# A change to a kernel

A Trainium2 kernel in raw Bass. Each change is traced through the code before it is run; then its result is given, and at the end why.

## The inputs

From the reference program:

~~~python
D_MODEL = 1024
BATCH = 1
SEQ = 512
DEPTH = 2
N_MIXERS = 2
N_RET_LAYERS = (DEPTH + 1) // 2
N_GDN_LAYERS = DEPTH // 2
RET_HEADS = 4
RET_QK_DIM = D_MODEL // RET_HEADS
RET_V_DIM = 2 * D_MODEL // RET_HEADS
RET_QK_W = RET_HEADS * RET_QK_DIM
RET_V_W = RET_HEADS * RET_V_DIM
RET_IN_W = 2 * RET_QK_W + 2 * RET_V_W
RET_CHUNK = 128
ROPE_BASE = 10000.0
GDN_HEADS = 8
GDN_K_DIM = D_MODEL // GDN_HEADS
GDN_V_DIM = D_MODEL // GDN_HEADS
GDN_QK_W = GDN_HEADS * GDN_K_DIM
GDN_V_W = GDN_HEADS * GDN_V_DIM
GDN_CONV_CH = 2 * GDN_QK_W + GDN_V_W
GDN_IN_W = GDN_CONV_CH + GDN_V_W + 2 * GDN_HEADS
GDN_CHUNK = 64
CONV_WIDTH = 4
D_FF = 4 * D_MODEL
EPS = 1e-6
kernel_name = "hybrid_retention_gated_deltanet_trunk"
_drawn_inputs = setup_inputs
def setup_inputs(seed: int = 0) -> dict:
    key = jax.random.key(seed)
    ks = jax.random.split(key, 16)
    nr, nd = N_RET_LAYERS, N_GDN_LAYERS
    nrm = jax.random.normal
    x = nrm(ks[0], (BATCH, SEQ, D_MODEL), jnp.float32)
    norm_gains = 1.0 + 0.02 * nrm(ks[1], (DEPTH, 4, D_MODEL), jnp.float32)
    ret_w_in = nrm(ks[2], (nr, D_MODEL, RET_IN_W), jnp.float32) * D_MODEL ** -0.5
    ret_gn_gain = 1.0 + 0.02 * nrm(ks[3], (nr, RET_V_W), jnp.float32)
    ret_w_out = nrm(ks[4], (nr, RET_V_W, D_MODEL), jnp.float32) * RET_V_W ** -0.5
    gdn_w_in = nrm(ks[5], (nd, D_MODEL, GDN_IN_W), jnp.float32) * D_MODEL ** -0.5
    gdn_conv_w = nrm(ks[6], (nd, CONV_WIDTH, GDN_CONV_CH), jnp.float32) * CONV_WIDTH ** -0.5
    gdn_a_log = jnp.log(jax.random.uniform(ks[7], (nd, GDN_HEADS), jnp.float32, 1.0, 16.0))
    dt = jnp.exp(jax.random.uniform(ks[8], (nd, GDN_HEADS), jnp.float32,
                                    float(np.log(1e-3)), float(np.log(1e-1))))
    gdn_dt_bias = dt + jnp.log(-jnp.expm1(-dt))
    gdn_norm_gain = 1.0 + 0.02 * nrm(ks[9], (nd, GDN_V_DIM), jnp.float32)
    gdn_w_out = nrm(ks[10], (nd, GDN_V_W, D_MODEL), jnp.float32) * GDN_V_W ** -0.5
    mlp_w_up = nrm(ks[11], (DEPTH, D_MODEL, D_FF), jnp.float32) * D_MODEL ** -0.5
    mlp_w_down = nrm(ks[12], (DEPTH, D_FF, D_MODEL), jnp.float32) * D_FF ** -0.5
    return {"x": x, "norm_gains": norm_gains,
            "ret_w_in": ret_w_in, "ret_gn_gain": ret_gn_gain, "ret_w_out": ret_w_out,
            "gdn_w_in": gdn_w_in, "gdn_conv_w": gdn_conv_w, "gdn_a_log": gdn_a_log,
            "gdn_dt_bias": gdn_dt_bias, "gdn_norm_gain": gdn_norm_gain, "gdn_w_out": gdn_w_out,
            "mlp_w_up": mlp_w_up, "mlp_w_down": mlp_w_down}
def setup_inputs(seed=0):
    import zlib
    import numpy as np
    out = dict(_drawn_inputs(seed))
    spreads = {}
    factors = {}
    for name, (base, spread) in spreads.items():
        noise = np.random.default_rng([zlib.crc32(name.encode()), seed]).standard_normal(out[name].shape)
        drawn = base * np.exp(spread * noise) if base else spread * noise
        out[name] = __import__('jax').numpy.asarray(drawn.astype(out[name].dtype))
    for name, factor in factors.items():
        out[name] = (out[name] * factor).astype(out[name].dtype)
    return out
~~~

## The kernel

This version passes the check below. Parts that the changes do not touch are left out, as marked.

~~~python
from contextlib import ExitStack
import numpy as np
import concourse.bass as bass
from concourse import mybir
F32 = mybir.dt.float32
F32R = mybir.dt.float32r
U8 = mybir.dt.uint8
BF16 = mybir.dt.bfloat16
ALU = mybir.AluOpType
ACT = mybir.ActivationFunctionType
AX = mybir.AxisListType
P = 128
D = 1024
T = 512
KT = D // P
TT = T // P
# ... lines 17 to 22 left out
CONV = 4
UNITS = GH * TT
BLOCK = 32
CK = 4
GC = 512
# ... lines 28 to 61 left out
def hybrid_trunk(nc, x, norm_gains, ret_w_in, ret_gn_gain, ret_w_out, gdn_w_in, gdn_conv_w, gdn_a_log,
# ... lines 63 to 65 left out
    KB = 1024
# ... lines 67 to 69 left out
    dump = plan.tile("dump", [P, D], BF16, dump_at)
    stat = plan.tile("stat", [P, 12, TT], F32)
    plan.at = (plan.at + 511) // 512 * 512
    resid_at = plan.place(16 * KB)
    resid = plan.tile("resid", [P, TT, D], F32, resid_at)
    kept = [nc.dram_tensor(f"kept{n}", (P, TT, D), F32, kind="Internal").ap() for n in range(2)]
    act_at = plan.place(32 * KB)
    act_hi = plan.tile("act_hi", [P, KT, T], F32R, act_at)
    act_lo = plan.tile("act_lo", [P, KT, T], F32R, act_at + 16 * KB)
# ... lines 79 to 82 left out
    gains = plan.tile("gains", [P, 2, D], F32, gains_at)
    SS_MIX, ROOT_MIX, SS_RES, ROOT_RES, NEWTON, RSTD_MIX, RSTD_RES, EPS_COL, SS_HALF, HALF_EPS = \
        0, 1, 2, 3, 4, 7, 8, 9, 10, 11
    eps = stat[:, EPS_COL, 0:1]
    big_at = plan.place(0)
    def big(name, shape, dtype, kb):
        made = plan.tile(name, shape, dtype, big_at + int(kb * KB))
        size = int(np.prod(shape[1:])) * {U8: 1, BF16: 2}.get(dtype, 4)
        assert big_at + int(kb * KB) + size <= nc.sbuf_usable_end
        return made
    normed = big("normed", [P, 2, D], F32, 64)
    mix = big("mix", [P, TT, D], F32, 80)
# ... lines 95 to 101 stand in the diff
    v_tm = big("v_tm", [P, 2, TT, D], F32, 32)
    gate = big("gate", [P, 2, TT, D], F32, 64)
    act_raw = big("act_raw", [P, 4, CK, 2 * P], F32, 32)
# ... lines 105 to 110 left out
    halves = [[(slice(0, CK), slice(0, 2 * P)), (slice(CK, KT), slice(0, 2 * P))],
              [(slice(0, CK), slice(2 * P, T)), (slice(CK, KT), slice(2 * P, T))]]
    s_parts = {which: [plan.tile(f"act_sum{which}{n}", [P, CK, 2 * P], F32R, at + 4 * n * KB)[:, :, :] for n in range(2)]
               for which, at in ((S1, resid_at), (S2, resid_at + 8 * KB), (N4, big_at + 8 * KB))}
    for which, (m, k) in ((A11, (0, 0)), (A12, (0, 1)), (S3, (1, 0)), (A22, (1, 1))):
        ks, ts = halves[m][k]
        s_parts[which] = [act_hi[:, ks, ts], act_lo[:, ks, ts]]
# ... lines 118 to 134 left out
    PLAIN_AT = [((0, 32), (24, 56)), ((0, 8), (32, 40))]
# ... lines 136 to 139 left out
    plain_hi = [[big(f"plain_hi{a}{b}", [P, 4, T], F32R, PLAIN_AT[a][b][0]) for b in range(2)] for a in range(2)]
    plain_lo = [[big(f"plain_lo{a}{b}", [P, 4, T], F32R, PLAIN_AT[a][b][1]) for b in range(2)] for a in range(2)]
# ... lines 142 to 146 left out
    t_hi = [plan.tile(f"t_hi{n}", [P, 2, GC], F32R, resid_at + 8 * n * KB) for n in range(2)]
    t_lo = [plan.tile(f"t_lo{n}", [P, 2, GC], F32R, resid_at + (8 * n + 4) * KB) for n in range(2)]
    side_hi = [big(f"side_hi{n}", [P, CK, GC], F32R, 8 * n) for n in range(4)]
# ... lines 150 to 155 stand in the diff
    gv = big("gv", [P, GH, T], F32, 16)
    gq = big("gq", [P, GH, T], F32, 32)
    gz = big("gz", [P, 2, TT, GC], F32, 48)
# ... lines 159 to 165 left out
    go_hi = big("go_hi", [P, KT, T], F32R, 0)
    go_lo = big("go_lo", [P, KT, T], F32R, 32)
    ba_hi = big("ba_hi", [P, KT, P], F32R, 32)
    ba_lo = big("ba_lo", [P, KT, P], F32R, 36)
# ... lines 170 to 193 left out
    tall = lambda b: b[:, :].rearrange("p (k t) -> p k t", k=4)
# ... lines 195 to 205 left out
    MLP = [take_mlp()]
    GDN_K, GDN_V, GDN_Q, GDN_Z, GDN_OUT = (take(2, 2) for _ in range(5))
# ... lines 208 to 210 left out
    NEXT_GROUP = [0, MLP[0][0][0], GDN_K[0], MLP[1][0][0], count[0]]
    GAIN_ROWS = [(None, (0, 0)), ((0, 1), (0, 2)), ((0, 3), (1, 0)), ((1, 1), (1, 2)), ((1, 3), None)]
    GAINS_LANDED = [16, 48, 80, 112, 128]
    with ExitStack() as ctx:
        banks = ctx.enter_context(nc.psum_tensor("banks", [P, 8, T], F32))
        bank = [banks[:, n, :] for n in range(8)]
        sems = {}
        def sem(name):
            if name not in sems:
                sems[name] = ctx.enter_context(nc.semaphore(name))
            return sems[name]
# ... lines 222 to 247 left out
        def vg_cols(u, which):
            first = 2 * D + u * D + GC * (which in (B12, B22))
            return slice(first, first + GC)
# ... lines 251 to 255 left out
            return bank[n if n < 4 else 4 + n % 4]
        def turned(b, m, k):
# ... lines 258 to 266 stand in the diff
                self.eng, self.sem, self.n = eng, sem(name), 0
            def link(self, ins):
                self.n += 1
                ins.then_inc(self.sem, 1)
                self.eng.wait_ge(self.sem, self.n)
# ... lines 272 to 275 left out
        bank_full = sem("bank_full")
        emptied = sem("emptied")
        block = ctx.enter_context(nc.Block())
        @block.sync
        def _(sp):
# ... lines 281 to 284 left out
            def stream_vg():
# ... lines 286 to 302 left out
                sp.dma_start(q_kept, qk_t[:, 4:KT, :]).then_inc(sem("kept"), 16)
# ... lines 304 to 326 left out
                sp.dma_start(resid[:, :, :], x[0].rearrange("(m p) d -> p m d", p=P)).then_inc(sem("resid_back"), 16)
# ... lines 328 to 332 left out
                sp.dma_start(qk_t[:, 4:KT, :], q_kept).then_inc(sem("vg_back"), 16)
# ... lines 334 to 339 left out
            def stream(start, groups, w, chunks, col0=0):
                c0 = start[1]
                rows = w.rearrange("(k p) n -> p k n", p=P)
                def load(g, j, cols):
                    if c0 or not isinstance(g, int):
                        sp.wait_ge(w_ready, g * (2 * chunks) + 2 * (c0 + j - 1))
# ... lines 346 to 353 stand in the diff
                    sp.dma_start(gains[:, 1, :], norm_gains[0, 0, :].partition_broadcast(P))\
                        .then_inc(sem("gains_landed"), 16)
                    for m in (2, 3):
                        sp.dma_start(resid[:, m, :], x[0, m * P:(m + 1) * P, :]).then_inc(sem(f"x_landed{m}"), 16)
# ... lines 358 to 363 left out
                with sp.Fori(0 if c0 else 2, groups) as g:
                    cols = bass.ds(sp.snap(g * GC + col0), GC)
                    for j in range(chunks):
                        load(g, j, cols)
            def stream_mlp(layer):
# ... lines 369 to 396 left out
                sp.dma_start(kept[layer], resid[:, :, :]).then_inc(sem("kept"), 16)
# ... lines 398 to 407 left out
                sp.dma_start(resid[:, :, :], kept[layer]).then_inc(sem("resid_back"), 16)
# ... lines 409 to 411 left out
            sp.dma_start(ba_raw[:, :, :], gdn_w_in[0].rearrange("(k p) n -> p k n", p=P)[:, :, 4 * D:GDN_IN])\
                .then_inc(sem("ba_landed"), 16)
            stream_mlp(0)
            for start, first in ((GDN_K, D), (GDN_V, 2 * D), (GDN_Q, 0), (GDN_Z, 3 * D)):
                stream(start, 2, gdn_w_in[0], 2, first)
            stream(GDN_OUT, 2, gdn_w_out[0], 2)
            stream_mlp(1)
# ... lines 419 to 427 stand in the diff
                for half in range(2):
                    pool.wait_ge(w_high, before + (half + 1))
                    for n in range(pieces):
                        k = half * CK // 2 + n
                        kt = slice(k, k + CK // 2 // pieces)
                        done = nc.gpsimd.tensor_tensor(LO[slot][:, kt, :], RAW[raw][:, kt, :],
                                                       HI[slot][:, kt, :].bitcast(F32), ALU.subtract)
# ... lines 435 to 445 left out
            def norm_share(b):
                for m in range(2):
                    pool.wait_ge(sem("residual_done"), TT * (b - 1) + m + 1)
# ... lines 449 to 458 left out
            pool.memset(ones_row[0:1, :], 1.0).then_inc(sem("warm_cleared"), 1)
# ... lines 460 to 477 left out
            pool.wait_ge(bank_full, 4 * GDN_K[0])
# ... lines 479 to 494 left out
            pool.wait_ge(bank_full, 4 * GDN_OUT[0])
# ... lines 496 to 510 left out
            pool.wait_ge(emptied, 4 * GDN_OUT[0])
# ... lines 512 to 534 left out
        def _(pe):
            def three(dst, sta_hi, sta_lo, mov_hi, mov_lo, first, last, adds=False):
                pe.matmul(dst, sta_hi, mov_hi, start=first, stop=False, skip_group_check=adds)
                pe.matmul(dst, sta_hi, mov_lo, start=False, stop=False, skip_group_check=adds)
                return pe.matmul(dst, sta_lo, mov_hi, start=False, stop=last, skip_group_check=adds)
            def part(c, j, parity, chunks, m, features_out, a_hi, a_lo, tokens=slice(0, T), fresh=False, slot=None,
                     within=None):
                hi, lo = HI[j % 2 if slot is None else slot], LO[j % 2 if slot is None else slot]
                mm = slice(m * P, (m + 1) * P)
# ... lines 544 to 574 left out
                    pe.wait_ge(sem("normed"), TT * b + m + 1)
# ... lines 576 to 579 left out
                    pe.wait_ge(sem("act_low"), 2 * (TT * b + m))
# ... lines 581 to 626 left out
            def half_products(u):
                for p in range(7):
# ... lines 629 to 634 left out
                    for half in range(2):
                        pe.wait_ge(sem("t_ready"), 2 * q + half + 1)
                        for r in range(2):
# ... lines 638 to 648 left out
                            mm = slice(r * P, (r + 1) * P)
# ... lines 650 to 657 left out
            def warm_up(n):
                for _ in range(n):
                    pe.matmul(bank[3][:, :], warm[:, 0:P], warm[:, P:P + T], start=True, stop=True)
# ... lines 661 to 664 left out
                        pe.wait_ge(sem("act_high") if acts is act_hi else sem("act_low"), 3 + j)
# ... lines 666 to 682 left out
            def begin(b, between=None, within=None):
# ... lines 684 to 701 left out
                    pe.wait_ge(sem("act_low"), 2 * (TT * b + 2))
# ... lines 703 to 712 left out
                pe.wait_ge(sem("act_low"), 2 * TT * (b + 1))
                if between:
                    between()
                for g in range(2):
                    for j in range(2):
                        for m in range(4):
                            done = part(c + 2 * g, j, g, 2, m, True, act_hi, act_lo, late, slot=slots[2 * g + j])
                            if j:
                                done.then_inc(bank_full, 1)
# ... lines 722 to 725 left out
            def rest(start, n):
                g0, c0, _ = start
                for i in range(2, n):
                    pe.wait_ge(emptied, 4 * (g0 + i - 1))
                    group(c0 + 2 * i, i % 2, 2, True, act_hi, act_lo)
            def retention():
                pe.wait_ge(sem("w_out"), 6 * VG)
                pe.wait_ge(sem("x_out"), 8 * (VG - 1))
                pe.wait_ge(sem("roped"), KT)
# ... lines 735 to 776 left out
            def first_ret_out():
                turns = {(0, 0): (6, 8), (0, 2): (8, 12), (1, 0): (12, 16)}
                for j in range(4):
                    for m in range(TT):
                        pe.wait_ge(sem("y_low"), TT * j + m + 1)
                        done = part(RET_OUT[1], j, 0, 4, m, False, y_hi, y_lo, fresh=m == 0)
                        if j == 3:
                            done.then_inc(bank_full, 1)
# ... lines 785 to 788 left out
            def mlp(layer):
                (g0, c0, u0), (g1, c1, _) = MLP[layer]
                base = 4 + HID_OPS * layer
                def product(u, p):
# ... lines 793 to 800 left out
                    for r in range(2):
                        if u or p > 1:
                            pe.wait_ge(out, (8 if chained == "x" else 6) * VG + 2 * (n - 1) + r + 1)
                        else:
                            pe.wait_ge(emptied, 4 * g0 + first + r + 1)
                        mm = slice(r * P, (r + 1) * P)
                        for kt in range(2):
                            done = three(bank[first + r][:, :], s_hi[:, kt, mm], s_lo[:, kt, mm],
# ... lines 809 to 811 left out
                def up_part(v, s):
                    j, m = s // 4, s % 4
                    if j == 0:
                        pe.wait_ge(emptied, 4 * (g0 + v - 1) + m + 1)
                    done = part(c0 + 2 * v, j, 1, 2, m, True, act_hi, act_lo, fresh=m == 0)
                    if j:
# ... lines 818 to 823 stand in the diff
                        if fresh and kt % (CK // 2) == 0:
                            pe.wait_ge(w_ready, 2 * (c1 + 2 * p + j) + 1 + kt // (CK // 2))
# ... lines 826 to 829 left out
                        mm = slice(m * P, (m + 1) * P)
                        done = three(bank[4 * p + m][:, :], plain_hi[layer][j][:, kt, mm], plain_lo[layer][j][:, kt, mm],
                                     HI[slot][:, kt, :], LO[slot][:, kt, :], j == 0 and kt == 0, j == 1 and kt == CK - 1)
                    if j:
                        done.then_inc(bank_full, 1)
# ... lines 835 to 844 left out
                for j in range(2):
                    for m in range(TT):
# ... lines 847 to 854 stand in the diff
                        turn_tile(2, 0)
                    last_part(1, m, j, m == 0, (lambda: turn_tile(2, 1)) if (m, j) == (3, 1) else None)
            def unit(t, u):
                return t[:, u // TT, u % TT * P:(u % TT + 1) * P]
            def drained(gi, m):
# ... lines 860 to 867 left out
                if gi == 5:
                    pe.wait_ge(sem("kq_squared"), GH + 4 + m + 1)
                    if m == 0:
                        pe.wait_ge(emptied, 4 * GDN_Z[0])
# ... lines 872 to 875 left out
            def turn_k(first):
                pe.wait_ge(emptied, 4 * GDN_V[0])
# ... lines 878 to 884 left out
            def turn_q(first):
                pe.wait_ge(emptied, 4 * GDN_Z[0])
# ... lines 887 to 891 left out
            def turn_v(first):
                pe.wait_ge(emptied, 4 * (GDN_Q[0] + 1))
# ... lines 894 to 910 left out
            def q_products(first, last):
                for h in range(first, last):
                    if h >= 6:
                        pe.wait_ge(sem("unit_scaled"), h - 3)
                    elif h >= 2:
                        pe.wait_ge(emptied, 4 * (GDN_OUT[0] - 1) + h - 1)
                    products(h, Q_BANK[h], gq).then_inc(sem("unit_prods"), 1)
            def triangles(first):
# ... lines 919 to 921 left out
                for i in range(2):
                    if first % 4 == 0:
                        pe.wait_ge(emptied, 4 * (g - 1) + 2 * i + 2)
# ... lines 925 to 959 left out
            def delta_rule():
# ... lines 961 to 1034 left out
                def cols(r):
# ... lines 1036 to 1109 left out
            def first_gdn_out():
                c = GDN_OUT[1]
                for m, j in ((0, 0), (1, 0), (2, 0), (0, 1), (3, 0), (1, 1), (2, 1), (3, 1)):
# ... lines 1113 to 1117 left out
                    done = part(c, j, 0, 2, m, False, go_hi, go_lo, fresh=m == 0)
                    if j:
                        done.then_inc(bank_full, 1)
# ... lines 1121 to 1133 stand in the diff
            for u in range(VG):
                half_products(u)
            retention()
# ... lines 1137 to 1145 left out
        def _(act):
            chain = Chain(act, "act_step")
            def high(raw, slot=None):
# ... lines 1149 to 1152 left out
            def split_half(c, slot, half):
                act.wait_ge(w_landed[c % 2], 16 * (c // 2))
                kt = slice(half * CK // 2, (half + 1) * CK // 2)
                act.activation(HI[slot][:, kt, :], w_raw[:, c % 2, kt, :], ACT.Copy).then_inc(w_high, 1)
# ... lines 1157 to 1162 left out
            def splits(start, i, chunks, first=1, last=None):
                g0, c0, u0 = start
                for j in range(first, (last or chunks) + 1):
                    act.wait_ge(w_landed[j % 2], i * (8 * chunks) + 16 * ((c0 + j) // 2))
                    if j == 1:
                        if g0 or not isinstance(i, int) or i:
                            act.wait_ge(bank_full, i * 4 + 4 * g0)
# ... lines 1170 to 1172 left out
            def empty(start, i, p, m, dst, func=ACT.Copy):
                act.wait_ge(bank_full, i * 4 + (4 * start[0] + m + 1))
                act.activation(dst, bank[4 * p + m][:, :], func).then_inc(emptied, 1)
# ... lines 1176 to 1180 left out
            def root(m, ss, to, bias, done):
                act.activation(stat[:, to, m:m + 1], stat[:, ss, m:m + 1], ACT.Sqrt, scale=1.0 / D, bias=bias)\
                    .then_inc(sem(done), 1)
            def sum_squares(src, m, where):
                chain.link(act.activation(dump[:, 0:src.shape[-1]], src, ACT.Square, accum_out=stat[:, where, m:m + 1]))
# ... lines 1186 to 1190 left out
            def half_squares(b, first=0, last=TT):
                for m in range(first, last):
                    act.wait_ge(emptied, 4 * (NEXT_GROUP[b] - 2) + m + 1)
# ... lines 1194 to 1196 left out
            def mix_root(b, m):
                if b == 0:
                    return
                if b % 2:
                    act.wait_ge(bank_full, 4 * (NEXT_GROUP[b] - 1) + m + 1)
# ... lines 1202 to 1204 left out
                else:
                    act.wait_ge(emptied, 4 * (NEXT_GROUP[b] - 1) + m + 1)
                    sum_squares(mix[:, m, GC:2 * GC], m, SS_MIX)
                act.wait_ge(sem("half_eps_made"), TT * b)
                root(m, SS_MIX, ROOT_MIX, stat[:, HALF_EPS, m:m + 1], "mix_rooted")
            def resid_root(b, m):
                if b:
                    act.wait_ge(sem("residual_done"), TT * (b - 1) + m + 1)
                else:
                    act.wait_ge(sem(f"x_landed{m}"), 32 if m < 2 else 16)
                sum_squares(resid[:, m, :], m, SS_RES)
                root(m, SS_RES, ROOT_RES, eps, "resid_rooted")
            def norm_share(b, m):
                act.wait_ge(sem("share_gained"), 2 * (b - 1) + m + 1)
                act.wait_ge(sem("rstd_made"), TT * b + m + 1)
                share = normed[:, m, GC:2 * GC]
                act.activation(share, share, ACT.Copy, scale=stat[:, RSTD_RES, m:m + 1])\
# ... lines 1222 to 1238 stand in the diff
            def head_splits(b, first, last):
                c = FIRST_CHUNK[b]
                for j in range(first, last):
# ... lines 1242 to 1246 left out
            def norms_of_last_mlp(ready):
# ... lines 1248 to 1260 left out
                act.wait_ge(bank_full, 4 * NEXT_GROUP[3])
# ... lines 1262 to 1269 left out
            def norms_of_delta(ready):
# ... lines 1271 to 1289 left out
                act.wait_ge(bank_full, 4 * NEXT_GROUP[2])
# ... lines 1291 to 1329 left out
            for m in range(2):
                act.dma_start(resid[:, m, GC:D], x[0, m * P:(m + 1) * P, GC:D]).then_inc(sem(f"x_landed{m}"), 16)
# ... lines 1332 to 1336 left out
            act.wait_ge(sem("normed"), TT)
# ... lines 1338 to 1360 left out
            def product_out(u, p):
                for r in range(2):
# ... lines 1363 to 1367 left out
                    else:
                        done = act.activation(vg_out(u, p, r), bank[vg_bank(u, p) + r][:, :], ACT.Copy,
                                              scale=-1.0 if p == 2 else 1.0)
# ... lines 1371 to 1453 left out
            def mlp(layer):
# ... lines 1455 to 1465 left out
                def hid_high(v, which):
# ... lines 1467 to 1475 left out
                    src = s3_made[:, :, :] if which == S3 else cells(relu, which)
# ... lines 1477 to 1482 left out
                def t_high(u, p):
# ... lines 1484 to 1494 left out
                    act.activation(t_hi[q % 2][:, :, :], raw[which][:, :, :], ACT.Copy).then_inc(sem("t_high"), 1)
# ... lines 1496 to 1501 left out
                def split_up(v, j):
                    c = c0 + 2 * v + j
                    act.wait_ge(w_landed[c % 2], 16 * (c // 2))
                    if v == 2:
                        act.wait_ge(bank_full, 4 * (g0 + 1)) if j else act.wait_ge(chunk_used, u0 + 1)
                    elif j:
                        act.wait_ge(bank_full, 4 * (g0 + v))
# ... lines 1509 to 1511 left out
                def split(v, j, between=None):
                    slot = split_up(v, j)
                    for half in range(2):
                        kt = slice(half * CK // 2, (half + 1) * CK // 2)
                        act.activation(HI[slot][:, kt, :], w_raw[:, slot, kt, :], ACT.Copy).then_inc(w_high, 1)
# ... lines 1517 to 1587 left out
                plain_high(PARTS - 1, 3)
                split(PARTS + 1, 0)
                half_squares(2 * layer + 2, 0, 3)
# ... lines 1591 to 1598 stand in the diff
            act.dma_start(conv_rows[:, :], gdn_conv_w[0].rearrange("j (k p) -> (j k) p", p=P))\
                .then_inc(sem("conv_rows_landed"), 16)
            act.dma_start(z_gain[:, :], gdn_norm_gain[0].partition_broadcast(P)).then_inc(sem("rows_landed"), 16)
# ... lines 1602 to 1605 left out
            act.activation(ba_hi[:, :, 0:2 * GH], ba_raw[:, :, :], ACT.Copy).then_inc(sem("ba_high"), 1)
            act.wait_ge(sem("ba_full"), 1)
            for half in range(2):
                act.activation(ba_t[:, 2 * half * P:2 * (half + 1) * P], bank[4 + half][:, 2 * P:T], ACT.Copy)\
                    .then_inc(sem("ba_out"), 1)
            order = [(GDN_K, gk, KT), (GDN_V, gv, 2 * KT), (GDN_Q, gq, 0)]
            def begin_taps(gi, m):
                start, dest, tile0 = order[gi // 2]
                p = gi % 2
                act.wait_ge(bank_full, 4 * (start[0] + p) + m + 1)
                act.activation(dest[:, 4 * p + m, :], bank[4 * p + m][:, :], ACT.Copy,
                               scale=conv_w[:, CONV - 1, tile0 + 4 * p + m:tile0 + 4 * p + m + 1])\
                    .then_inc(sem("taps_begun"), 1)
            def silu(gi):
                for m in range(4):
                    act.wait_ge(emptied, 4 * (order[gi // 2][0][0] + gi % 2) + m + 1)
# ... lines 1622 to 1655 left out
            for gi in range(8):
# ... lines 1657 to 1661 left out
                elif gi == 0:
# ... lines 1663 to 1667 left out
                    act.activation(conv_w[:, :, :].rearrange("p j k -> p (j k)"), bank[5][:, 2 * P:2 * P + rows],
                                   ACT.Copy).then_inc(sem("small_out"), 1)
                    act.wait_ge(sem("small_out"), 3)
                if gi == 1:
                    for m in range(4):
                        begin_taps(gi, m)
                    act.wait_ge(bank_full, 4 * GDN_K[0] + 8)
# ... lines 1675 to 1688 left out
                if gi == 2:
                    act.wait_ge(sem("g_summed"), 1)
                    act.activation(g_rows[:, :], bank[7][0:UNITS, P:2 * P], ACT.Copy).then_inc(sem("g_rows_out"), 1)
# ... lines 1692 to 1784 left out
            def scaled_heads(dst, b, q, n, column, done):
                for r in range(4):
                    h = 4 * q + r
                    u = h * TT + n
                    last = act.activation(dst[:, h, :], bank[b][:, r * P:(r + 1) * P], ACT.Copy,
                                          scale=col[:, column, u:u + 1])
# ... lines 1791 to 1814 left out
        def _(dve):
# ... lines 1816 to 1829 left out
            def col_of(n, m):
                return stat[:, n, m:m + 1]
            def first_half(b, more):
                g0 = NEXT_GROUP[b] - 2
                dve.wait_ge(sem("gains_landed"), GAINS_LANDED[b])
                dve.wait_ge(emptied, 4 * g0)
                def gained(m):
                    dve.wait_ge(sem("half_squared"), TT * (b - 1) + m + 1)
                    dve.tensor_scalar(col_of(HALF_EPS, m), col_of(SS_HALF, m), 1.0 / D, EPS, ALU.mult, ALU.add)\
                        .then_inc(sem("half_eps_made"), 1)
                    dve.tensor_tensor(mix[:, m, 0:GC], mix[:, m, 0:GC], gains[:, 0, 0:GC], ALU.mult)\
                        .then_inc(sem("half_gained"), 1)
# ... lines 1842 to 1847 left out
            def take_out(b, p, m, more):
                dve.wait_ge(bank_full, 4 * (NEXT_GROUP[b] - 2 + p) + m + 1)
                dst = mix[:, m, p * GC:(p + 1) * GC]
                if p and not more:
                    dve.wait_ge(sem("bank_squared"), TT * (b // 2) + m + 1)
                    dve.tensor_tensor(dst, bank[4 + m][:, :], gains[:, 0, GC:2 * GC], ALU.mult).then_inc(emptied, 1)
                elif more:
                    dve.tensor_tensor(dst, dst, bank[4 * p + m][:, :], ALU.add).then_inc(emptied, 1)
                else:
                    dve.tensor_copy(dst, bank[4 * p + m][:, :]).then_inc(emptied, 1)
            def mix_rstd(b, m):
                dve.wait_ge(sem("mix_rooted"), TT * (b - 1) + m + 1)
                link(inv_root(col_of(SS_MIX, m), col_of(ROOT_MIX, m), lambda n: col_of(NEWTON + n, m),
                              col_of(RSTD_MIX, m), 1.0 / D, col_of(HALF_EPS, m)))
            def add_mix(b, m):
                dve.wait_ge(sem("half_gained"), TT * b)
                high = slice(GC, 2 * GC)
                dve.wait_ge(emptied, 4 * (NEXT_GROUP[b] - 1) + m + 1)
                if b % 2 == 0:
                    link(dve.tensor_tensor(mix[:, m, high], mix[:, m, high], gains[:, 0, high], ALU.mult))
                dve.scalar_tensor_tensor(resid[:, m, :], mix[:, m, :], col_of(RSTD_MIX, m), resid[:, m, :],
                                         ALU.mult, ALU.add).then_inc(sem("residual_done"), 1)
            def norm_tile(b, m):
                if b:
                    dve.wait_ge(sem("residual_done"), TT * (b - 1) + m + 1)
                dve.wait_ge(sem("resid_rooted"), TT * b + m + 1)
                inv_root(col_of(SS_RES, m), col_of(ROOT_RES, m), lambda n: col_of(NEWTON + n, m),
                         col_of(RSTD_RES, m), 1.0 / D).then_inc(sem("rstd_made"), 1)
# ... lines 1876 to 1878 left out
                elif b:
                    dve.wait_ge(sem("acts_transposed"), TT * (b - 1) + m + 3)
# ... lines 1881 to 1888 stand in the diff
                cols = slice(0, GC if b and m < 2 else D)
                dve.scalar_tensor_tensor(normed[:, m % 2, cols], resid[:, m, cols], col_of(RSTD_RES, m),
                                         gains[:, 1, cols], ALU.mult, ALU.mult).then_inc(sem("normed"), 1)
            def last_tile(m):
                low, high = slice(0, GC), slice(GC, 2 * GC)
                take_out(4, 1, m, True)
                dve.wait_ge(emptied, 4 * (NEXT_GROUP[4] - 1) + m + 1)
                gained = normed[:, m % 2, high]
                link(dve.tensor_tensor(gained, mix[:, m, high], gains[:, 0, high], ALU.mult))
                mix_rstd(4, m)
                dve.wait_ge(sem("half_gained"), TT * 4)
                dve.scalar_tensor_tensor(resid[:, m, low], mix[:, m, low], col_of(RSTD_MIX, m), resid[:, m, low],
# ... lines 1901 to 1916 stand in the diff
                    done = dve.tensor_tensor(act_lo[where], src, act_hi[where].bitcast(F32), ALU.subtract)
                    if (first + n) % 4 == 0:
                        done.then_inc(sem("act_low"), 1)
            def low_head(b, j):
                c, slot = FIRST_CHUNK[b] + j, HEAD_SLOTS[b][j]
                dve.wait_ge(w_ready, 2 * c)
                for half in range(2):
                    dve.wait_ge(w_high, 2 * c + half + 1)
                    kt = slice(half * CK // 2, (half + 1) * CK // 2)
                    dve.tensor_tensor(LO[slot][:, kt, :], RAW[c % 2][:, kt, :], HI[slot][:, kt, :].bitcast(F32),
# ... lines 1927 to 1934 stand in the diff
                    take_out(b, 1, 1, more)
                    add_mix(b, 0)
                    mix_rstd(b, 1)
                    add_mix(b, 1)
                if b == 4:
# ... lines 1940 to 1950 stand in the diff
                    take_out(b, 1, 3, more)
                if b:
# ... lines 1953 to 1955 left out
                if b:
                    mix_rstd(b, 2)
                    add_mix(b, 2)
                    mix_rstd(b, 3)
# ... lines 1960 to 1964 left out
                if b == 2:
                    add_mix(b, 3)
                    low_acts(b, 2)
                norm_tile(b, 3)
                if b != 2:
                    low_acts(b, 2)
                if b:
                    low_head(b, 3)
# ... lines 1973 to 1981 stand in the diff
            def roped(n):
                dve.wait_ge(emptied, 2 * n + 2)
# ... lines 1984 to 1988 left out
                dve.tensor_tensor(x1, rope_tmp[:, 0, :], rope_tmp[:, 1, :], ALU.subtract)
                dve.tensor_tensor(x2, rope_tmp[:, 2, :], rope_tmp[:, 3, :], ALU.add).then_inc(sem("roped"), 1)
                dve.wait_ge(sem("roped"), n + 1)
            def act_sums():
                dve.wait_ge(sem("act_low"), 2 * TT)
                for n, (m, k) in enumerate(((0, 0), (0, 1), (1, 0), (1, 1))):
                    ks, ts = halves[m][k]
                    made = dve.tensor_tensor(act_raw[:, n, :, :], act_hi[:, ks, ts].bitcast(F32),
# ... lines 1997 to 2003 left out
            def fourth_act_sum():
                dve.wait_ge(bank_full, 8)
                dve.tensor_tensor(n4_raw[:, :, :], act_raw[:, 0, :, :], act_raw[:, 1, :, :], ALU.add)\
                    .then_inc(sem("s_made"), 1)
            def sum_low(which):
# ... lines 2009 to 2011 left out
                dve.tensor_tensor(lo, raw, hi.bitcast(F32), ALU.subtract).then_inc(sem("hid_low"), 1)
# ... lines 2013 to 2017 left out
            def first_sum(u):
                dve.wait_ge(sem("quarter_landed0"), 16 * (u + 1))
                dve.wait_ge(sem("quarter_landed2"), 16 * (u + 1))
                if u == 0:
                    dve.wait_ge(bank_full, 8)
# ... lines 2023 to 2040 left out
            def quarter_low(u, p):
                q = 7 * u + p
                for half in range(2):
                    dve.wait_ge(sem("t_high"), 2 * q + half + 1)
                    kt = slice(2 * half, 2 * half + 2)
                    dve.tensor_tensor(LO[q % 2][:, kt, :], vg_raw(u, p)[:, kt, :], HI[q % 2][:, kt, :].bitcast(F32),
                                      ALU.subtract).then_inc(sem("t_ready"), 1)
# ... lines 2048 to 2126 left out
            def low_y(first, last):
                for n in range(first, last):
                    h, m = n // TT, n % TT
                    dve.wait_ge(sem("y_high"), n + 1)
                    where = (slice(None), slice(4 * h, 4 * h + 4), slice(m * P, (m + 1) * P))
# ... lines 2132 to 2149 left out
            def mlp(layer):
# ... lines 2151 to 2174 left out
                def hid_low(v, which):
                    dve.wait_ge(sem("hid_high"), base + 7 * v + which + 1)
                    src = s3_made[:, :, :] if which == S3 else cells(relu, which)
# ... lines 2178 to 2487 left out
            def low_out(n):
                for half in range(2):
                    dve.wait_ge(sem("o_high"), 2 * n + half + 1)
                    where = (slice(None), slice(4 * half, 4 * half + 4), slice(n * P, (n + 1) * P))
# ... lines 2492 to 2566 left out
~~~

## The check

Each version is built for the chip and then run in the instruction-level simulator with its race detector on. The run must end, and the outputs must be finite and agree with the reference within bounds. A version can fail by a data race, a semaphore race, a deadlock, NaN or inf, wrong values, a read of memory that it has not written, or a refusal by the build. The simulator fills memory that was never written with NaN and refuses most reads of bytes that still belong to an earlier tile.

## Change 1, to the kernel above

~~~diff
--- before.py
+++ after.py
@@ -95,7 +95,6 @@
     warm = big("warm", [P, P + T], BF16, 0)
     ones_row = big("ones_row", [P, P], F32, 2)
     gain_row = big("gain_row", [P, D], F32, 3)
-    gain_col = big("gain_col", [P, KT], F32, 7)
     raw_side = [big(f"raw_side{n}", [P, CK, GC], F32, 80 + 8 * n) for n in range(2)]
     RAW = [w_raw[:, 0, :, :], w_raw[:, 1, :, :]] + [t[:, :, :] for t in raw_side]
     qk_t = big("qk_t", [P, 2 * KT, T], F32, 0)
@@ -150,6 +149,7 @@
     side_lo = [big(f"side_lo{n}", [P, CK, GC], F32R, 32 + 8 * n) for n in range(4)]
     HI = [w_hi[:, 0, :, :], w_hi[:, 1, :, :]] + [t[:, :, :] for t in side_hi]
     LO = [w_lo[:, 0, :, :], w_lo[:, 1, :, :]] + [t[:, :, :] for t in side_lo]
+    FINAL = (slice(GC, GC + GC // 2), slice(GC + GC // 2, D))
     TAIL_SLOTS = (0, 1, 0, 2)
     HEAD_SLOTS = [(0, 1, 4, 5), (0, 1, 3, 4), (3, 4, 0, 1), (0, 1, 4, 5)]
     gk = big("gk", [P, GH, T], F32, 0)
@@ -258,9 +258,9 @@
             if m < 2:
                 return bank[(0 if b else 4) + 2 * m + k // 4][:, k % 4 * P:(k % 4 + 1) * P]
             return bank[k // 2][:, (2 + k % 2) * P:(3 + k % 2) * P]
-        def turned_pieces(m):
+        def turned_pieces(b, m):
             if m < 2:
-                return [(4 * h, 4, tall(bank[2 * m + h])) for h in range(2)]
+                return [(4 * h, 4, tall(bank[(0 if b else 4) + 2 * m + h])) for h in range(2)]
             return [(2 * q, 2, tall(bank[q])[:, 2:4, :]) for q in range(4)]
         class Chain:
             def __init__(self, eng, name):
@@ -346,8 +346,8 @@
                     sp.dma_start(w_raw[:, j % 2, :, :], rows[:, j * CK:(j + 1) * CK, cols])\
                         .then_inc(w_landed[j % 2], 16)
                 if c0 == 0:
+                    sp.dma_start(gain_row[0:1, :], norm_gains[0, 0:1, :]).then_inc(sem("gain_row_landed"), 16)
                     sp.dma_start(resid[:, 0, 0:GC], x[0, 0:P, 0:GC]).then_inc(sem("x_landed0"), 16)
-                    sp.dma_start(gain_row[0:1, :], norm_gains[0, 0:1, :]).then_inc(sem("gain_row_landed"), 16)
                     sp.dma_start(resid[:, 1, 0:GC], x[0, P:2 * P, 0:GC]).then_inc(sem("x_landed1"), 16)
                     load(0, 0, slice(col0, col0 + GC))
                     load(0, 1, slice(col0, col0 + GC))
@@ -419,9 +419,10 @@
             for m in range(TT):
                 sp.wait_ge(sem("residual_low"), m + 1)
                 sp.dma_start(out[0, m * P:(m + 1) * P, 0:GC], resid[:, m, 0:GC]).then_inc(sem("stored"), 16)
-                sp.wait_ge(sem("residual_done"), 3 * TT + m + 1)
-                sp.dma_start(out[0, m * P:(m + 1) * P, GC:D], resid[:, m, GC:D]).then_inc(sem("stored"), 16)
-            sp.wait_ge(sem("stored"), 16 * 2 * TT)
+                cols = slice(GC, D) if m < TT - 1 else FINAL[1]
+                sp.wait_ge(sem("residual_done"), 3 * TT + m + (1 if m < TT - 1 else 2))
+                sp.dma_start(out[0, m * P:(m + 1) * P, cols], resid[:, m, cols]).then_inc(sem("stored"), 16)
+            sp.wait_ge(sem("stored"), 16 * (2 * TT + 1))
         @block.gpsimd
         def _(pool):
             def low_part(raw, before, slot, pieces=1):
@@ -818,6 +819,14 @@
                         done.then_inc(bank_full, 1)
                     elif m == 3:
                         done.then_inc(chunk_used, 1)
+                def final_part():
+                    for n in range(2):
+                        cols = slice(n * GC // 2, (n + 1) * GC // 2)
+                        for kt in range(CK):
+                            mm = slice(3 * P, 4 * P)
+                            done = three(bank[7][:, cols], plain_hi[1][1][:, kt, mm], plain_lo[1][1][:, kt, mm],
+                                         HI[1][:, kt, cols], LO[1][:, kt, cols], False, kt == CK - 1, True)
+                        done.then_inc(bank_full if n else sem("final_half"), 1)
                 def last_part(p, m, j, fresh, within=None):
                     slot = j
                     for kt in range(CK):
@@ -847,8 +856,9 @@
                         last_part(0, m, j, m == 0)
                 pe.wait_ge(emptied, 4 * g1)
                 if layer:
-                    for m, j in ((0, 0), (1, 0), (0, 1), (1, 1), (2, 0), (2, 1), (3, 0), (3, 1)):
+                    for m, j in ((0, 0), (1, 0), (0, 1), (1, 1), (2, 0), (2, 1), (3, 0)):
                         last_part(1, m, j, m == 0)
+                    final_part()
                     return
                 for m, j in ((0, 0), (1, 0), (0, 1), (1, 1), (2, 0), (3, 0), (2, 1), (3, 1)):
                     if (m, j) == (3, 1):
@@ -1121,13 +1131,12 @@
                     elif m == 3:
                         done.then_inc(chunk_used, 1)
             pe.wait_ge(sem("warm_cleared"), 2)
-            warm_up(8)
+            warm_up(4)
             pe.wait_ge(sem("gain_row_landed"), 16)
-            for k in range(KT):
-                turned_row = pe.matmul(bank[0][:, k:k + 1], gain_row[0:1, k * P:(k + 1) * P], ones_row[0:1, 0:1],
-                                       start=True, stop=True)
-            turned_row.then_inc(sem("gain_row_turned"), 1)
-            warm_up(8)
+            for h in range(2):
+                pe.matmul(bank[h][:, :], ones_row[0:1, :], gain_row[0:1, h * GC:(h + 1) * GC], start=True, stop=True)\
+                    .then_inc(sem("gain_spread"), 1)
+            warm_up(4)
             pe.wait_ge(sem("const_landed"), 16)
             begin(0)
             rest(RET_QK, 4)
@@ -1222,17 +1231,14 @@
                     .then_inc(sem("normed_share"), 1)
             def high_acts(b, m):
                 act.wait_ge(sem("acts_transposed"), TT * b + m + 1)
-                for first, n, src in turned_pieces(m):
+                for first, n, src in turned_pieces(b, m):
                     done = act.activation(act_hi[:, first:first + n, m * P:(m + 1) * P], src, ACT.Copy)
                     if (first + n) % 4 == 0:
                         done.then_inc(sem("act_high"), 1)
             def first_acts(m, h):
                 act.wait_ge(sem("acts_transposed") if h else sem("turned_low"), m + 1)
-                act.wait_ge(sem("gain_col_made"), 1)
-                for k in range(4 * h, 4 * h + 4):
-                    done = act.activation(act_hi[:, k, m * P:(m + 1) * P], turned(0, m, k), ACT.Copy,
-                                          scale=gain_col[:, k:k + 1])
-                done.then_inc(sem("act_high"), 1)
+                act.activation(act_hi[:, 4 * h:4 * h + 4, m * P:(m + 1) * P], tall(bank[4 + 2 * m + h]), ACT.Copy)\
+                    .then_inc(sem("act_high"), 1)
             def first_split(half):
                 kt = slice(half * CK // 2, (half + 1) * CK // 2)
                 act.activation(HI[0][:, kt, :], w_raw[:, 0, kt, :], ACT.Copy).then_inc(w_high, 1)
@@ -1591,8 +1597,17 @@
                 split(PARTS + 1, 1)
                 half_squares(2 * layer + 2, 3)
                 if layer:
-                    for m in range(TT):
+                    for m in range(TT - 1):
                         mix_root(4, m)
+                    act.wait_ge(sem("final_taken"), 1)
+                    act.activation(dump[:, 0:GC // 2], mix[:, 3, FINAL[0]], ACT.Square, accum_out=stat[:, SS_RES, 3:4])\
+                        .then_inc(sem("final_squared"), 1)
+                    act.wait_ge(emptied, 4 * NEXT_GROUP[4])
+                    sum_squares(mix[:, 3, FINAL[1]], 3, SS_MIX)
+                    act.wait_ge(sem("final_eps_made"), 1)
+                    root(3, SS_MIX, ROOT_MIX, stat[:, HALF_EPS, 3:4], "mix_rooted")
+                    act.wait_ge(sem("residual_done"), 3 * TT + 4)
+                    act.dma_start(out[0, 3 * P:4 * P, FINAL[0]], resid[:, 3, FINAL[0]]).then_inc(sem("stored"), 16)
                 else:
                     norms(2, MLP[0][1][2] + 2)
             mlp(0)
@@ -1881,8 +1896,9 @@
                 if b == 0 and m < 2:
                     for h, name in enumerate(("normed_low", "normed")):
                         cols = slice(h * GC, (h + 1) * GC)
-                        dve.tensor_scalar(normed[:, m, cols], resid[:, m, cols], col_of(RSTD_RES, m), None, ALU.mult)\
-                            .then_inc(sem(name), 1)
+                        dve.wait_ge(sem("gain_spread"), h + 1)
+                        dve.scalar_tensor_tensor(normed[:, m, cols], resid[:, m, cols], col_of(RSTD_RES, m),
+                                                 bank[h][:, :], ALU.mult, ALU.mult).then_inc(sem(name), 1)
                     return
                 if b == 0:
                     dve.wait_ge(sem("gains_landed"), GAINS_LANDED[0])
@@ -1901,16 +1917,31 @@
                                          ALU.mult, ALU.add).then_inc(sem("residual_low"), 1)
                 dve.scalar_tensor_tensor(resid[:, m, high], gained, col_of(RSTD_MIX, m), resid[:, m, high],
                                          ALU.mult, ALU.add).then_inc(sem("residual_done"), 1)
-            def first_low_acts(m):
-                for h in range(2):
-                    dve.wait_ge(sem("act_high"), 2 * m + h + 1)
-                    for k in range(4 * h, 4 * h + 4):
-                        where = (slice(None), k, slice(m * P, (m + 1) * P))
-                        done = dve.scalar_tensor_tensor(act_lo[where], turned(0, m, k), gain_col[:, k:k + 1],
-                                                        act_hi[where].bitcast(F32), ALU.mult, ALU.subtract)
-                    done.then_inc(sem("act_low"), 1)
+            def final_tile():
+                low, high = slice(0, GC), slice(GC, 2 * GC)
+                dve.wait_ge(sem("final_half"), 1)
+                dve.tensor_tensor(mix[:, 3, FINAL[0]], mix[:, 3, FINAL[0]], bank[7][:, 0:GC // 2], ALU.add)\
+                    .then_inc(sem("final_taken"), 1)
+                dve.wait_ge(sem("final_taken"), 1)
+                dve.tensor_tensor(normed[:, 1, FINAL[0]], mix[:, 3, FINAL[0]], gains[:, 0, FINAL[0]], ALU.mult)
+                dve.wait_ge(sem("final_squared"), 1)
+                dve.wait_ge(sem("half_eps_made"), TT * 4)
+                dve.tensor_scalar(col_of(HALF_EPS, 3), col_of(SS_RES, 3), 1.0 / D, col_of(HALF_EPS, 3), ALU.mult, ALU.add)\
+                    .then_inc(sem("final_eps_made"), 1)
+                dve.wait_ge(bank_full, 4 * NEXT_GROUP[4])
+                dve.tensor_tensor(mix[:, 3, FINAL[1]], mix[:, 3, FINAL[1]], bank[7][:, GC // 2:GC], ALU.add)\
+                    .then_inc(emptied, 1)
+                dve.wait_ge(emptied, 4 * NEXT_GROUP[4])
+                link(dve.tensor_tensor(normed[:, 1, FINAL[1]], mix[:, 3, FINAL[1]], gains[:, 0, FINAL[1]], ALU.mult))
+                mix_rstd(4, 3)
+                dve.wait_ge(sem("half_gained"), TT * 4)
+                dve.scalar_tensor_tensor(resid[:, 3, low], mix[:, 3, low], col_of(RSTD_MIX, 3), resid[:, 3, low],
+                                         ALU.mult, ALU.add).then_inc(sem("residual_low"), 1)
+                for cols in FINAL:
+                    dve.scalar_tensor_tensor(resid[:, 3, cols], normed[:, 1, cols], col_of(RSTD_MIX, 3), resid[:, 3, cols],
+                                             ALU.mult, ALU.add).then_inc(sem("residual_done"), 1)
             def low_acts(b, m):
-                for first, n, src in turned_pieces(m):
+                for first, n, src in turned_pieces(b, m):
                     if first % 4 == 0:
                         dve.wait_ge(sem("act_high"), 2 * (TT * b + m) + first // 4 + 1)
                     where = (slice(None), slice(first, first + n), slice(m * P, (m + 1) * P))
@@ -1927,8 +1958,9 @@
                                       ALU.subtract).then_inc(w_ready, 1)
             def norms(b, more=False):
                 if b == 4:
-                    for m in range(TT):
+                    for m in range(TT - 1):
                         last_tile(m)
+                    final_tile()
                 elif b:
                     take_out(b, 1, 0, more)
                     mix_rstd(b, 0)
@@ -1940,11 +1972,8 @@
                     return
                 norm_tile(b, 0)
                 norm_tile(b, 1)
-                for m in range(2):
-                    if b:
-                        low_acts(b, m)
-                    else:
-                        first_low_acts(m)
+                low_acts(b, 0)
+                low_acts(b, 1)
                 if b:
                     take_out(b, 1, 2, more)
                 if b == 2:
@@ -1973,9 +2002,6 @@
                 low_acts(b, 3)
             dve.memset(stat[:, :, :], EPS).then_inc(sem("eps_set"), 1)
             dve.wait_ge(sem("eps_set"), 1)
-            dve.wait_ge(sem("gain_row_turned"), 1)
-            dve.tensor_copy(gain_col[:, :], bank[0][:, 0:KT]).then_inc(sem("gain_col_made"), 1)
-            dve.wait_ge(sem("gain_col_made"), 1)
             norms(0)
             dve.wait_ge(sem("rope_landed"), 16)
             cos, sin = rope[:, 0, :], rope[:, 1, :]
~~~

### Trace

1. The diff in order.
 - `gain_col` is removed; `FINAL` names columns 512:768 and 768:1024.
 - `turned_pieces(b, m)` uses banks 4..7 for b == 0, m < 2.
 - SP issues the `gain_row` load first. Its final stores split tile 3, and the `stored` total becomes 16 * 9.
 - PE gains `final_part`, two 256-column halves of bank 7, with `final_half` and then `bank_full`.
 - PE start-up: two K=1 matmuls spread the gain over banks 0 and 1 (`gain_spread`); warm-ups become 4 and 4.
 - ACT: `first_acts` copies whole banks unscaled; the final part of `mlp` squares in two pieces and stores FINAL[0].
 - DVE: `norm_tile` multiplies by `bank[h]`; `first_low_acts` gives way to `low_acts`; `final_tile` replaces `last_tile(3)`; the `gain_col` copy and waits go.

2. Who writes the operands of the gain spread? `pool.memset(ones_row[0:1, :], 1.0)` fills all 128 columns of row 0, behind `warm_cleared` 2. `gain_row[0:1, :]` is loaded in full, behind `gain_row_landed` 16. Stationary is 1x128 and moving is 1x512 fp32, so the output is 128x512, exactly one bank. In bytes, `ones_row` spans 2048..2560 and `gain_row` 3072..7168, disjoint. Each row of `bank[h]` receives gain columns h*512 onward, as the multiply needs.

3. Can DVE read a bank before it is filled? h=0 waits `gain_spread` 1 and h=1 waits 2; PE matmuls complete in order. The operands are resid (SBUF), a stat column and one PSUM tensor, which the Trainium skill's PSUM page allows for VectorE (at most one tensor input from PSUM). `warm_up(4)` writes bank 3 meanwhile, a different bank.

4. Can PE overwrite banks 0 and 1 while tile 1 is still being normed? Tiles 0 and 1 are transposed into banks 4..7. The transposes k=4..7 of tile m wait on `normed` m+1, and `normed` 2 follows DVE's last read of bank 1. Parts need `act_high` 3 or more, which tile 1 supplies. The exact order inside `begin` is left out; nothing printed places a write into bank 0 or 1 ahead of the `normed` 2 wait.

5. Do the first activations keep their layout and counts? For b=0, m=0 the pieces are (0, 4, bank 4) and (4, 4, bank 5); for m=1, banks 6 and 7. `turned(0, m, k)` gives bank 4+2m+k//4 at column k%4*128, the same. `act_high` and `act_low` each rise by 2 per tile, as before. The gain is now in the transposed values, so dropping `scale` is right. For b > 0 the pieces stay on banks 0..3. Closed.

6. Final counts. `residual_done` stands at 12 before block 4, then 13, 14, 15 for tiles 0..2, and 16, 17 for the two FINAL pieces. SP waits 12+3+2 = 17 for FINAL[1]; ACT waits 16 for FINAL[0]. `stored`: SP issues 4 low, 3 high and 1 quarter, ACT 1, so 9 DMAs and 144. `mix_rooted` gets three roots plus one, matching `mix_rstd(4, 3)`, which waits 16. `emptied` reaches 4*NEXT_GROUP[4] by the single increment in `final_tile`. No count is short.

7. Is there a cycle? PE does not wait in `final_part`. DVE: `final_half`, `final_taken`, `final_squared` (ACT, itself behind `final_taken`), then `bank_full`, `emptied`. ACT: `final_squared`, `emptied`, `final_eps_made`, root. Every wait has an earlier producer, so there is no deadlock.

8. The statistics of tile 3. SS_RES holds the squares of 512:768. HALF_EPS becomes SS_RES/D + (SS_HALF/D + EPS), and SS_MIX holds 768:1024, so the root covers all 1024 columns. `dump` is written twice on ACT; the second write is behind `emptied`, which DVE raises after waiting `final_squared`, so they are ordered. `normed[:, 1, ...]` is last read for tile 1 by DVE, whose own waits in `last_tile(2)` (`emptied`, `link`) come before the overwrite, and the later reads of both new pieces lie behind `link` and `mix_rooted`. The arithmetic closes.

9. Accumulation in bank 7. `last_part(1, 3, 0)` starts with `start` true at kt == 0 over 512 columns. `final_part` uses `start` False everywhere: n=0, kt=0..3 gives 12 matmuls on columns 0:256; n=1 gives 12 on 256:512. The written bits are set on all columns, so each half adds. The slot-1 weights were already awaited for earlier tiles with j=1. Values are right if the accesses do not meet.

10. Do they meet? PE after n=0: `done.then_inc(bank_full if n else sem("final_half"), 1)` raises `final_half`, and the queue goes straight on to `three(bank[7][:, cols], ...)` for columns 256:512, with no wait. DVE: `dve.wait_ge(sem("final_half"), 1)` and then `tensor_tensor(..., bank[7][:, 0:GC // 2], ALU.add)`. The columns differ (bytes 0..1023 against 1024..2047 of the bank), but both are in the one 2 KiB bank 7, on all four quadrants.

11. Could something delay either side? PE has 12 matmuls of 256 columns left, about 1.3 µs even at 2.4 GHz. The DVE read, roughly 0.4 µs, starts as soon as `final_half` arrives, provided tiles 0..2 are done. If DVE is still on tile 2, the read may come later, but nothing forces it behind `bank_full`; that wait stands only ahead of the second half. The Trainium skill's PSUM page states that a TensorE write and a VectorE access to the same bank and quadrant collide even at disjoint columns, and that software must guard by bank and quadrant. No semaphore does that here.

12. The earlier scheme had no such overlap in this tile: `take_out(4, 1, 3, True)` waited for `bank_full` of the whole tile before touching bank 7. ACT reads the sum from `mix`, not PSUM, so only the DVE read is exposed.

13. The spread gain, the new counts and the split statistics hold on the printed lines. One fault found is the DVE read of the left half of bank 7 beside PE writes to its right half, unordered by any wait. The forecast is a PSUM bank conflict; the residual doubt is whether DVE lags enough that the two never overlap, or whether the check works only on bytes.

Verdict before the run: it fails with a data race (chance of passing: 30 in 100).

### Result

The version failed with a data race.

~~~text
PsumBankConflict: PSUM bank conflict (core 0): DVE READ(banks) and the earlier PE WRITE(banks) both use PSUM bank 7, partitions 0-31, and nothing orders them: the earlier instruction is PE instruction #7029 and engine DVE is only synchronized with PE instructions through #7017.
Prior Instruction I-9033 :  PE Matmult out=[dt.float32@banks_set+3840:[[4096, 128], [1, 256]]] in=[dt.float32r@w_hi_56_set+3840:[[4096, 128], [1, 256]], dt.float32r@plain_lo11_162_set+1920:[[2048, 128], [1, 128]]] start_tensor_calc=False stop_tensor_calc=True tile_size=(128, 128) tile_position=(0, 0)  update:S[bank_full]++1
Current Instruction I-14369 : DVE TensorTensor wait:S[final_half]>=1 out=[dt.float32@mix_60_set+3584:[[4096, 128], [1, 256]]] in=[dt.float32@mix_60_set+3584:[[4096, 128], [1, 256]], dt.float32@banks_set+3584:[[4096, 128], [1, 256]]] op=AluOpType.add  update:S[final_taken]++1
~~~

## Trying a fix

Step 10 found this: DVE I-14369 reads `banks+3584`, bank 7's left half, after `final_half`, while PE I-9033 writes `banks+3840`, its right half; DVE knows PE only through #7017, not #7029. Giving the right half's whole sum its own bank, 0, orders this without losing the overlap.

~~~diff
--- before.py
+++ after.py
@@ -821,10 +821,15 @@
                         done.then_inc(chunk_used, 1)
                 def final_part():
+                    mm = slice(3 * P, 4 * P)
                     for n in range(2):
                         cols = slice(n * GC // 2, (n + 1) * GC // 2)
-                        for kt in range(CK):
-                            mm = slice(3 * P, 4 * P)
-                            done = three(bank[7][:, cols], plain_hi[1][1][:, kt, mm], plain_lo[1][1][:, kt, mm],
-                                         HI[1][:, kt, cols], LO[1][:, kt, cols], False, kt == CK - 1, True)
+                        if n:
+                            pe.wait_ge(emptied, 4 * g1 + 1)
+                        dst = bank[0 if n else 7][:, 0:GC // 2]
+                        for j in range(2):
+                            for kt in range(CK):
+                                done = three(dst, plain_hi[1][j][:, kt, mm], plain_lo[1][j][:, kt, mm],
+                                             HI[j][:, kt, cols], LO[j][:, kt, cols], j == 0 and kt == 0,
+                                             j == 1 and kt == CK - 1)
                         done.then_inc(bank_full if n else sem("final_half"), 1)
                 def last_part(p, m, j, fresh, within=None):
@@ -857,5 +862,5 @@
                 pe.wait_ge(emptied, 4 * g1)
                 if layer:
-                    for m, j in ((0, 0), (1, 0), (0, 1), (1, 1), (2, 0), (2, 1), (3, 0)):
+                    for m, j in ((0, 0), (1, 0), (0, 1), (1, 1), (2, 0), (2, 1)):
                         last_part(1, m, j, m == 0)
                     final_part()
@@ -1930,5 +1935,5 @@
                     .then_inc(sem("final_eps_made"), 1)
                 dve.wait_ge(bank_full, 4 * NEXT_GROUP[4])
-                dve.tensor_tensor(mix[:, 3, FINAL[1]], mix[:, 3, FINAL[1]], bank[7][:, GC // 2:GC], ALU.add)\
+                dve.tensor_tensor(mix[:, 3, FINAL[1]], mix[:, 3, FINAL[1]], bank[0][:, 0:GC // 2], ALU.add)\
                     .then_inc(emptied, 1)
                 dve.wait_ge(emptied, 4 * NEXT_GROUP[4])
~~~

Bank 7 is complete when DVE reads it, and PE then writes only bank 0, which `emptied` 4 * g1 + 1 frees after the likely `take_out(4, 0, 0, ...)`. Each half now starts and stops its own accumulation, and both weight slots were awaited at m == 0. The risks are a left-out reader of bank 0, a left-out `chunk_used` increment on the removed `last_part(1, 3, 0)`, and a second fault behind this one. None looks probable, so a pass is expected. Chance of passing: 80 in 100.

The patched version passed the check.

The run confirms that `final_tile` can read bank 7 while PE fills bank 0, and shows no second fault; the patched version was not run on a chip. The patch sets no order between the DVE read and the matmuls of the right half, as the try put it; it moves those matmuls out of bank 7. That cures the fault and keeps the early drain. It gives up the single 512-column pass for `j == 0` of tile 3: 48 matmuls replace 36, and PE gains one wait. That `take_out` frees bank 0, and that dropping `last_part(1, 3, 0)` loses no needed `chunk_used`, were guesses at left-out lines.

## Why change 1 failed

The deciding rule is in the Trainium skill's PSUM page: order two engines by bank and quadrant, not by address. Before the change, `take_out` waited for tile 3's last `bank_full` before any read of bank 7, and PE wrote nothing there afterwards.

A run on a chip can go wrong too: the page reports error 1004 and mostly wrong data for a read that collides with a TensorE write. Whether the two streams would really overlap in time was not run.

The trace in hindsight. The forecast was right, by the real cause. Step 10 decided it, and step 11 found that no wait on either engine closes the gap.

Step 4 rested on left-out lines of `begin`. The printed `act_high` wait starts at 3, and `first_acts(1, 0)` supplies that after `turned_low` 2, so this wait alone does not show that DVE's last read of bank 1 is over. The patched version keeps the gain spread over banks 0 and 1, the new `turned_pieces`, the split statistics and the split store of tile 3, which settles those doubts for the check. The doubt whether the checker works only on bytes is settled by the message: it works by bank. Step 11's timing stays not run.

To carry over. When a change lets one engine drain part of a PSUM bank early, check that no access by another engine to any column of that bank and quadrant is still unordered with the read. A semaphore raised between the two column halves does not cover the second half's matmuls.
